# A change to a kernel

A Trainium2 kernel in Tile for eight cores. Each change is traced through the code before it is run; then its result is given, and at the end why.

## The inputs

From the reference program:

~~~python
D_MODEL = 1024
BATCH = 1
SEQ = 2048
DEPTH = 1
CHUNK = 64
Q_BLOCK = 128
EPS = 1e-6
MLA_HEADS = 8
QK_NOPE_DIM = 64
QK_ROPE_DIM = 32
V_HEAD_DIM = 128
Q_LORA_RANK = 384
KV_LORA_RANK = 256
MLA_WIDTH = MLA_HEADS * V_HEAD_DIM
ROPE_THETA = 10000.0
GMLP_GROUPS = 8
GMLP_GROUP_DIM = 128
GMLP_WIDTH = GMLP_GROUPS * GMLP_GROUP_DIM
SPATIAL_BLOCK = 128
D_MIX = MLA_WIDTH + GMLP_WIDTH
IN_SPLITS = (
    Q_LORA_RANK,
    KV_LORA_RANK,
    QK_ROPE_DIM,
    MLA_WIDTH,
    GMLP_WIDTH,
    GMLP_WIDTH,
    GMLP_WIDTH,
)
D_IN = sum(IN_SPLITS)
kernel_name = "hybrid_gmlp_mla_parallel_heads"
_first_inputs = setup_float32
_narrow_inputs = setup_float32
~~~

The reference program's inputs, by name, type and shape, before any split over the cores:

~~~text
x: bfloat16 [1, 2048, 1024]
norm_in_g: bfloat16 [1024]
w_in: bfloat16 [1024, 4768]
q_norm_g: bfloat16 [384]
w_uq: bfloat16 [384, 768]
kv_norm_g: bfloat16 [256]
w_ukv: bfloat16 [256, 1536]
gmlp_ln_g: bfloat16 [1024]
gmlp_ln_b: bfloat16 [1024]
w_spatial: bfloat16 [8, 128, 128]
b_spatial: bfloat16 [8, 128]
out_norm_mla_g: bfloat16 [1024]
out_norm_gmlp_g: bfloat16 [1024]
w_out: bfloat16 [2048, 1024]
final_norm_g: bfloat16 [1024]
~~~

## The kernel

This version passes the check below.

~~~python
import math
import numpy as np
import concourse.bass as bass
from concourse import mybir
from concourse.masks import make_identity
from concourse.libnrt import (
    PhysicalAddress,
    get_dma_mask_from_physical,
    logical_to_physical_core_id,
)
F32 = mybir.dt.float32
F16 = mybir.dt.float16
BF16 = mybir.dt.bfloat16
ACTF = mybir.ActivationFunctionType
ALU = mybir.AluOpType
AX = mybir.AxisListType
D = 1024
SEQ = 2048
EPS = 1e-6
C_KR = 640
C_GM = 672
C_U = 1696
C_V = 2720
C_GG = 3744
F1 = 772
KA = 116
GROUPS = [list(range(8))]
POOL = mybir.EngineType.Pool
SP = mybir.EngineType.SP
def input_shard_spec():
    return {"x": (None, ("core_a", "core_b", "hbm"), None)}
def _angles():
    pos = np.arange(SEQ, dtype=np.float32)
    inv = (np.float32(10000.0) ** (-np.arange(0, 32, 2, dtype=np.float32) / np.float32(32))).astype(np.float32)
    ang = (pos[:, None] * inv[None, :]).astype(np.float32)
    return np.cos(ang), np.sin(ang)
def _rope_cols():
    c, s = _angles()
    t = np.ones((128, SEQ), np.float32)
    t[64:80], t[80:96] = c.T, c.T
    t[96:112], t[112:128] = -s.T, s.T
    return (t * np.float32(1.0 / math.sqrt(96.0))).astype(np.float32)
def _rope_rows():
    c, s = _angles()
    return np.concatenate([c, c, -s, s], axis=1).astype(np.float32)
def _mask_rows():
    t = np.zeros((8, 32, 512), np.float16)
    for i in range(16):
        r, o = i // 2, (i % 2) * 128
        t[r, 4 + i, o:o + 64] = -60000.0
        t[r, 4 + i, 256 + o + 64:256 + o + 128] = 60000.0
    t[:, 0:4, 256:512] = 1.0
    return t
def _peer(arm, to):
    first = arm.logical - arm.logical % 8
    phys = logical_to_physical_core_id(first + to, arm.node_id_4 & 1, trn_type="TRN2")
    pa = PhysicalAddress.from_phys(phys)
    mask = get_dma_mask_from_physical(arm.pa.phys, phys)
    return pa, mask
def kernel(tc, ins, outs):
    nc = tc.nc
    from contextlib import ExitStack
    rope_d = nc.inline_tensor(_rope_cols(), name="rope_c")
    rope2_d = nc.inline_tensor(_rope_rows(), name="rope_r")
    mask_d = nc.inline_tensor(_mask_rows(), name="mask_r")
    x_d = ins["x"].rearrange("o s d -> (o s) d")
    out_d = outs[0].rearrange("o s d -> (o s) d")
    win_d = ins["w_in"].rearrange("(c p) n -> p c n", p=128)
    wuq_d = ins["w_uq"].rearrange("(c p) n -> p c n", p=128)
    wukv_d = ins["w_ukv"].rearrange("(c p) n -> p c n", p=128)
    wout_d = ins["w_out"].rearrange("(c p) n -> p c n", p=128)
    def row(nm):
        return ins[nm].rearrange("(o n) -> o n", o=1)
    st = ExitStack()
    with st:
        sb = st.enter_context(tc.sbuf_pool(name="sb", bufs=1))
        ps = st.enter_context(tc.psum_pool(name="ps", bufs=1))
        BUFS = {"mm": 2, "s": 4, "o": 2}
        def psum(tag, shape, dt, name):
            return ps.tile(shape, dt, tag=tag, bufs=BUFS[tag], name=name)
        def rot(tag, bufs, shape, dt, name):
            return sb.tile(shape, dt, tag=tag, bufs=bufs, name=name)
        def behind(inst, prev):
            tc.add_manual_dep(inst.ins, prev.ins.name,
                              mybir.DependencyInfo(mybir.DependencyClass.NoSync, mybir.DependencyReason.SCHED_ONLY),
                              reason="issue order")
            return inst
        mhalf = sb.tile([128, 2], F32, name="mhalf")
        nc.gpsimd.memset(mhalf[:], -0.5)
        warm = sb.tile([128, 2], F32, name="warm")
        nc.gpsimd.memset(warm[:], 1.0)
        warm2 = sb.tile([128, 2], F32, name="warm2")
        nc.gpsimd.tensor_tensor(out=warm2[:], in0=warm[:], in1=mhalf[:], op=ALU.pow)
        warm3 = sb.tile([128, 2], F32, name="warm3")
        nc.scalar.activation(out=warm3[:], in_=warm[:], func=ACTF.Gelu)
        xt = sb.tile([128, 2, D], BF16, name="xt")
        nc.sync.dma_start(out=xt[:, 0, :], in_=x_d[0:128, :])
        grow = sb.tile([8, 128], BF16, name="grow")
        nc.scalar.dma_start(out=grow[:], in_=ins["norm_in_g"].rearrange("(c p) -> c p", p=128))
        gin = sb.tile([128, 8], F32, name="gin")
        nc.sync.dma_start(out=xt[:, 1, :], in_=x_d[128:256, :])
        idt = sb.tile([128, 128], F16, name="idt")
        make_identity(nc, idt[:])
        heat = sb.tile([128, 512], BF16, name="heat")
        nc.vector.memset(heat[:], 0.0)
        for i in range(10):
            hp_ = psum("mm", [128, 512], F32, "heat_ps")
            hm = nc.tensor.matmul(hp_[:], lhsT=heat[:, 0:128], rhs=heat[:], start=True, stop=True)
            if i > 5:
                behind(hm, gmm)
            if i == 5:
                gps = psum("o", [128, 8], F32, "gps")
                gmm = behind(nc.tensor.matmul(gps[:], lhsT=grow[:], rhs=idt[0:8, 0:8], start=True, stop=True), hm)
        w_lat = rot("w_lat", 1, [128, 8, C_GM], BF16, "w_lat")
        for c0, c1 in ((384, C_GM), (0, 384)):
            for j in range(2):
                nc.sync.dma_start(out=w_lat[:, 4 * j:4 * j + 4, c0:c1], in_=win_d[:, 4 * j:4 * j + 4, c0:c1])
        gL = sb.tile([128, 640], BF16, name="gL")
        nc.sync.dma_start(out=gL[:, 0:384], in_=row("q_norm_g").broadcast_to([128, 384]))
        nc.sync.dma_start(out=gL[:, 384:640], in_=row("kv_norm_g").broadcast_to([128, 256]))
        wukv = rot("p6", 3, [128, 2, 8, 192], BF16, "wukv")
        nc.sync.dma_start(out=wukv[:].rearrange("p c h d -> p c (h d)"), in_=wukv_d)
        wuq = rot("p6", 3, [128, 3, 768], BF16, "wuq")
        nc.sync.dma_start(out=wuq[:], in_=wuq_d)
        pid = nc.gpsimd.partition_id()
        rope = sb.tile([128, 256], F32, name="rope")
        rope2 = sb.tile([128, 2, 64], F32, name="rope2")
        nc.gpsimd.dma_start(out=rope2[:], in_=rope2_d[bass.ds(pid * 256, 256), :].rearrange("(b p) f -> p b f", p=128))
        rope_ld = nc.gpsimd.dma_start(out=rope[:], in_=rope_d[:, bass.ds(pid * 256, 256)])
        def load_cols(tag, name, c0, q=nc.sync, prev=None):
            t = rot(tag, 2, [128, 8, 1024], BF16, name)
            for j in range(2):
                d = q.dma_start(out=t[:, :, j * 512:(j + 1) * 512],
                                in_=win_d[:, :, c0 + j * 512:c0 + (j + 1) * 512])
                if prev is not None:
                    behind(d, prev)
            return t
        gr = sb.tile([32, 128], BF16, name="gr")
        nc.vector.memset(gr[:], 0.0)
        for i, nm in enumerate(("out_norm_mla_g", "out_norm_gmlp_g")):
            nc.sync.dma_start(out=gr[8 * i:8 * i + 8, :], in_=ins[nm].rearrange("(c p) -> c p", p=128))
        w_v = load_cols("wa", "w_v", C_V)
        w_u = rot("wa", 2, [128, 8, 1024], BF16, "w_u")
        nc.sync.dma_start(out=w_u[:, :, 0:512], in_=win_d[:, :, C_U:C_U + 512])
        snd1 = rot("snd1", 1, [128, 8, F1], F16, "snd1")
        rcv1 = sb.tile([128, 8, F1], F16, name="rcv1")
        oneh = sb.tile([128, 4], F32, name="oneh")
        ones1 = sb.tile([128, 1], BF16, name="ones1")
        latn = [sb.tile([128, 768], F16, name=f"latn{i}") for i in range(2)]
        negm = [sb.tile([128, 128], F16, name=f"negm{i}") for i in range(4)]
        for i in range(2):
            nc.vector.memset(latn[i][:, 640:768], 0.0)
        nc.vector.memset(snd1[:, :, 512 + 128:512 + 130], 1.0)
        nc.vector.memset(snd1[:, :, 512 + 258:512 + 260], 1.0)
        nc.vector.tensor_copy(out=oneh[:], in_=idt[:, 96:100])
        nc.vector.memset(ones1[:], 1.0)
        for i in range(4):
            nc.vector.memset(negm[i][:], 0.0)
        idb = sb.tile([128, 128], BF16, name="idb")
        nc.vector.tensor_copy(out=idb[:], in_=idt[:])
        def rsqrt(name, ms, n, prev=None, more=None, eng=nc.gpsimd):
            r_ = sb.tile([128, 2], F32, name=name)
            t_ = rot("rs_t", 4, [128, 2], F32, name + "_t")
            plus = eng.tensor_scalar(out=t_[:, 0:n], in0=ms, scalar1=EPS if more is None else more,
                                     scalar2=None if more is None else EPS, op0=ALU.add,
                                     **({} if more is None else {"op1": ALU.add}))
            inst = nc.gpsimd.tensor_tensor(out=r_[:, 0:n], in0=t_[:, 0:n], in1=mhalf[:, 0:n], op=ALU.pow)
            if prev is not None:
                behind(inst if eng is nc.vector else plus, prev)
            return r_, inst
        yT = sb.tile([128, 8, 256], F16, name="yT")
        sqd = sb.tile([128, 1024], BF16, name="sqd")
        x_pow = None
        for rb in range(2):
            ssx = sb.tile([128, 2], F32, name=f"ssx{rb}")
            nc.scalar.activation(out=sqd[:, 0:512], in_=xt[:, rb, 0:512], func=ACTF.Square, accum_out=ssx[:, 0:1],
                                 scale=1.0 / 32.0)
            nc.vector.scalar_tensor_tensor(out=sqd[:, 512:1024], in0=xt[:, rb, 512:1024], scalar=1.0 / 1024,
                                           in1=xt[:, rb, 512:1024], op0=ALU.mult, op1=ALU.mult, accum_out=ssx[:, 1:2])
            rx, x_pow = rsqrt(f"rx{rb}", ssx[:, 0:1], 1, x_pow, more=ssx[:, 1:2], eng=nc.vector)
            xn = rot("x2", 4, [128, D], F16, f"xn{rb}")
            xs = nc.vector.tensor_scalar(out=xn[:], in0=xt[:, rb, :], scalar1=rx[:, 0:1], scalar2=None, op0=ALU.mult)
            if rb == 0:
                behind(nc.vector.tensor_copy(out=gin[:], in_=gps[:]), xs)
            for c0, c1 in ((0, 5), (5, 8)):
                tp = psum("s", [128, c1 - c0, 128], F16, "xT_ps")
                for c in range(c0, c1):
                    nc.tensor.transpose(tp[:, c - c0, :], xn[:, c * 128:(c + 1) * 128], idt[:])
                dst = yT[:, c0:c1, rb * 128:(rb + 1) * 128]
                if c0 == 0:
                    nc.vector.tensor_tensor(out=dst, in0=tp[:], in1=gin[:, c0:c1].unsqueeze(2).broadcast_to([128, c1, 128]),
                                            op=ALU.mult)
                else:
                    for c in range(c0, c1):
                        nc.scalar.activation(out=dst[:, c - c0, :], in_=tp[:, c - c0, :], func=ACTF.Copy,
                                             scale=gin[:, c:c + 1])
        behind(rope_ld, x_pow)
        mrow = sb.tile([128, 512], F16, name="mrow")
        behind(nc.gpsimd.dma_start(out=mrow[96:128, :], in_=mask_d[bass.ds(pid, 1), :, :].rearrange("o p f -> (o p) f")),
               rope_ld)
        latT = sb.tile([128, 6, 256], F16, name="latT")
        wqa = rot("p6", 3, [128, 3, 8, 128], BF16, "wqa")
        wq4 = wuq[:].rearrange("p c (h d) -> p c h d", h=8)
        wkk = sb.tile([128, 2, 8, 64], BF16, name="wkk")
        lps = {}
        lat_mm = {}
        sslat = {}
        def lat_proj(part, rb, prev=None):
            c0, c1 = (384, 672) if part == "k" else (0, 384)
            lp = lps[part, rb] = psum("mm" if part == "k" else "s", [128, c1 - c0], F32, f"lps_{part}{rb}")
            for c in range(8):
                mm = nc.tensor.matmul(lp[:], lhsT=yT[:, c, rb * 128:(rb + 1) * 128], rhs=w_lat[:, c, c0:c1],
                                      start=(c == 0), stop=(c == 7))
                if prev is not None:
                    behind(mm, prev)
            lat_mm[part, rb] = mm
        def lat_stat(part, rb, prev=None):
            n = 256 if part == "k" else 384
            ss = sslat[part, rb] = sb.tile([128, 1], F32, name=f"ss_{part}{rb}")
            sq = nc.scalar.activation(out=sqd[:, 0:n], in_=lps[part, rb][:, 0:n], func=ACTF.Square, accum_out=ss[:],
                                      scale=1.0 / math.sqrt(n))
            if prev is not None:
                behind(sq, prev)
        def lat_k(rb):
            lps_k, ln_ = lps["k", rb], latn[rb]
            kr = rot("kr", 2, [128, 2, 32], F32, "kr")
            nc.vector.tensor_tensor(out=kr[:, 0, :], in0=lps_k[:, 256:288], in1=rope2[:, rb, 0:32], op=ALU.mult)
            nc.vector.tensor_tensor(out=kr[:, 1, 0:16], in0=lps_k[:, 272:288], in1=rope2[:, rb, 32:48], op=ALU.mult)
            nc.vector.tensor_tensor(out=kr[:, 1, 16:32], in0=lps_k[:, 256:272], in1=rope2[:, rb, 48:64], op=ALU.mult)
            nc.vector.tensor_tensor(out=ln_[:, 704:736], in0=kr[:, 0, :], in1=kr[:, 1, :], op=ALU.add)
            rl, pw = rsqrt(f"rk{rb}", sslat["k", rb][:], 1, x_pow)
            done = nc.vector.scalar_tensor_tensor(out=ln_[:, 384:640], in0=lps_k[:, 0:256], scalar=rl[:, 0:1],
                                                  in1=gL[:, 384:640], op0=ALU.mult, op1=ALU.mult)
            ktp = psum("o", [128, 3, 128], F16, "ktp")
            for c in range(3):
                tr = behind(nc.tensor.transpose(ktp[:, c, :], ln_[:, 384 + c * 128:512 + c * 128], idt[:]),
                            lat_mm["q", rb])
            cp = nc.scalar.copy(out=latT[:, 3:6, rb * 128:(rb + 1) * 128], in_=ktp[:])
            return pw, done, tr, cp
        lat_proj("k", 0)
        lat_proj("k", 1)
        lat_proj("q", 0)
        lat_stat("k", 0)
        lat_stat("k", 1)
        x_pow, lat_done, tr, cp = lat_k(0)
        lat_proj("q", 1, tr)
        lat_stat("q", 0, cp)
        x_pow, lat_done, tr, cp = lat_k(1)
        lat_stat("q", 1)
        behind(nc.vector.tensor_copy(out=wkk[:].rearrange("p c h d -> p (c h) d"),
                                     in_=wukv[:, :, :, 0:64].rearrange("p c h d -> p (c h) d")), lat_done)
        for rb in range(1):
            for j in range(2):
                vps = psum("mm", [128, 4, 128], F32, "vps")
                for c in range(2):
                    nc.tensor.matmul(vps[:], lhsT=latT[:, 3 + c, rb * 128:(rb + 1) * 128],
                                     rhs=wukv[:, c, 4 * j:4 * j + 4, 64:192], start=(c == 0), stop=(c == 1))
                nc.scalar.copy(out=snd1[:, 4 * j:4 * j + 4, 512 + rb * 130:512 + rb * 130 + 128], in_=vps[:])
        for rb in range(2):
            tok = slice(rb * 128, (rb + 1) * 128)
            ln_ = latn[rb]
            rl, x_pow = rsqrt(f"rq{rb}", sslat["q", rb][:], 1, x_pow)
            lat_done = nc.vector.scalar_tensor_tensor(out=ln_[:, 0:384], in0=lps["q", rb][:], scalar=rl[:, 0:1],
                                                      in1=gL[:, 0:384], op0=ALU.mult, op1=ALU.mult)
            qtp = psum("s", [128, 3, 128], F16, "qtp")
            for c in range(3):
                nc.tensor.transpose(qtp[:, c, :], ln_[:, c * 128:(c + 1) * 128], idt[:])
            nc.vector.tensor_copy(out=latT[:, 0:3, tok], in_=qtp[:])
            if rb == 0:
                behind(nc.vector.tensor_copy(out=wqa[:, :, :, 0:96], in_=wq4[:]), lat_done)
        for rb in range(1, 2):
            for j in range(2):
                vps = psum("mm", [128, 4, 128], F32, "vps")
                for c in range(2):
                    nc.tensor.matmul(vps[:], lhsT=latT[:, 3 + c, rb * 128:(rb + 1) * 128],
                                     rhs=wukv[:, c, 4 * j:4 * j + 4, 64:192], start=(c == 0), stop=(c == 1))
                nc.scalar.copy(out=snd1[:, 4 * j:4 * j + 4, 512 + rb * 130:512 + rb * 130 + 128], in_=vps[:])
        behind(nc.gpsimd.tensor_copy(out=wqa[:, :, :, 96:112], in_=wq4[:, :, :, 80:96]), x_pow)
        behind(nc.gpsimd.tensor_copy(out=wqa[:, :, :, 112:128], in_=wq4[:, :, :, 64:80]), x_pow)
        kro = behind(nc.gpsimd.tensor_copy(out=snd1[64:96, :, 256:512],
                                           in_=latT[64:96, 5, :].unsqueeze(1).broadcast_to([32, 8, 256])), x_pow)
        mro = behind(nc.gpsimd.tensor_copy(out=snd1[96:128, :, 256:512],
                                           in_=mrow[96:128, 256:512].unsqueeze(1).broadcast_to([32, 8, 256])), kro)
        for hp in range(4):
            kps = psum("o", [128, 256], F32, "kps")
            for c in range(2):
                nc.tensor.matmul(kps[:], lhsT=wkk[:, c, 2 * hp:2 * hp + 2, :].rearrange("p h d -> p (h d)"),
                                 rhs=latT[:, 3 + c, :], start=(c == 0), stop=(c == 1))
            nc.scalar.copy(out=snd1[0:64, 2 * hp, 256:512], in_=kps[0:64, :])
            nc.scalar.copy(out=snd1[0:64, 2 * hp + 1, 256:512], in_=kps[64:128, :])
        for hp in range(4):
            qps = psum("s", [128, 2, 256], F32, "qps")
            for j in range(2):
                for c in range(3):
                    q_mm = nc.tensor.matmul(qps[:, j, :], lhsT=wqa[:, c, 2 * hp + j, :], rhs=latT[:, c, :],
                                            start=(c == 0), stop=(c == 2))
            hs = slice(2 * hp, 2 * hp + 2)
            nc.vector.tensor_tensor(out=snd1[:, hs, 0:256], in0=qps[:],
                                    in1=rope[:].unsqueeze(1).broadcast_to([128, 2, 256]), op=ALU.mult)
            nc.vector.tensor_tensor(out=snd1[64:96, hs, 0:256], in0=snd1[64:96, hs, 0:256],
                                    in1=snd1[96:128, hs, 0:256], op=ALU.add)
            (nc.vector if hp == 3 else nc.gpsimd).tensor_copy(
                out=snd1[96:128, hs, 0:256], in_=mrow[96:128, 0:256].unsqueeze(1).broadcast_to([32, 2, 256]))
        with tc.collective(replica_groups=GROUPS, shared_outs=[rcv1[:]], sems=1) as cc:
            (recv,) = cc.sems
            inc = cc.remote_dma_broadcast_einops(rcv1[:], snd1[:], remote_sem=recv, rearrange="R p S f -> S p R f")
            cc.wait_inc(recv, inc, acquire=[rcv1[:]])
            sent = cc.last_trigger
        behind(nc.gpsimd.dma_start(out=w_u[:, :, 512:1024], in_=win_d[:, :, C_U + 512:C_U + 1024]), sent)
        w_gg = load_cols("wb", "w_gg", C_GG, nc.gpsimd, sent)
        lng = sb.tile([128, 1024], BF16, name="lng")
        behind(nc.gpsimd.dma_start(out=lng[:], in_=row("gmlp_ln_g").broadcast_to([128, 1024])), sent)
        lnb = sb.tile([128, 1024], BF16, name="lnb")
        behind(nc.gpsimd.dma_start(out=lnb[:], in_=row("gmlp_ln_b").broadcast_to([128, 1024])), sent)
        w_gm = load_cols("wb", "w_gm", C_GM, nc.gpsimd, sent)
        wsp = sb.tile([128, 8, 128], BF16, name="wsp")
        behind(nc.gpsimd.dma_start(out=wsp[:], in_=ins["w_spatial"].rearrange("g t s -> t g s")), sent)
        bsp = sb.tile([128, 1024], BF16, name="bsp")
        behind(nc.gpsimd.dma_start(out=bsp[:], in_=ins["b_spatial"].rearrange("(o g) n -> o (g n)", o=1).broadcast_to([128, 1024])), sent)
        fin = rot("gB", 1, [128, 1024], BF16, "fin")
        behind(nc.gpsimd.dma_start(out=fin[:], in_=row("final_norm_g").broadcast_to([128, 1024])), sent)
        gT_ps = psum("o", [128, 32], BF16, "gT_ps")
        nc.tensor.transpose(gT_ps[:], gr[:], idb[0:32, 0:32])
        gT = sb.tile([128, 32], F32, name="gT")
        nc.vector.tensor_copy(out=gT[:], in_=gT_ps[:])
        OM_G, OG_G = 0, 8
        def gcol(base, c):
            return gT[:, base + c:base + c + 1]
        vh = sb.tile([128, 2, 1024], F16, name="vh")
        for rb in range(2):
            vg = rot("vg", 2, [128, 1024], F16, "vg")
            bst = rot("bst", 2, [128, 2, 6], F32, "bst")
            for j in range(2):
                vp = psum("mm", [128, 512], F32, "vp")
                for c in range(8):
                    mm = nc.tensor.matmul(vp[:], lhsT=yT[:, c, rb * 128:(rb + 1) * 128],
                                          rhs=w_v[:, c, j * 512:(j + 1) * 512], start=(c == 0), stop=(c == 7))
                    if rb == 0 and j == 0:
                        behind(mm, q_mm)
                nc.scalar.activation(out=vg[:, j * 512:(j + 1) * 512], in_=vp[:], func=ACTF.Gelu)
                nc.vector.bn_stats(out=bst[:, j, :], in_=vg[:, j * 512:(j + 1) * 512])
            mv = rot("mv", 2, [128, 2], F32, "mv")
            nc.vector.bn_aggr(out=mv[:], in_=bst[:])
            rv, _ = rsqrt(f"rv{rb}", mv[:, 1:2], 1)
            nc.vector.tensor_scalar(out=vh[:, rb, :], in0=vg[:], scalar1=mv[:, 0:1], scalar2=rv[:, 0:1],
                                    op0=ALU.subtract, op1=ALU.mult)
        uT = sb.tile([128, 8, 256], BF16, name="uT")
        sgm = sb.tile([128, 8, 256], BF16, name="sgm")
        sgg = sb.tile([128, 8, 256], BF16, name="sgg")
        def gate_unit(w_, dst, fn, base, fp):
            up = psum("mm", [128, 2, 256], F32, "up")
            for j in range(2):
                f = fp * 2 + j
                for c in range(8):
                    nc.tensor.matmul(up[:, j, :], lhsT=w_[:, c, f * 128:(f + 1) * 128], rhs=yT[:, c, :],
                                     start=(c == 0), stop=(c == 7))
            if fn is None:
                th = sb.tile([128, 2, 256], F32, name="th")
                nc.scalar.activation(out=th[:], in_=up[:], func=ACTF.Tanh, scale=0.5)
                nc.vector.scalar_tensor_tensor(out=dst[:, 2 * fp:2 * fp + 2, :], in0=th[:], scalar=1.0, in1=up[:],
                                               op0=ALU.add, op1=ALU.mult)
                for j in range(2):
                    f = fp * 2 + j
                    nc.vector.tensor_scalar(out=dst[:, f, :], in0=dst[:, f, :], scalar1=gcol(base, f), scalar2=0.5,
                                            op0=ALU.mult, op1=ALU.mult)
                return None
            act = nc.scalar.activation(out=dst[:, 2 * fp:2 * fp + 2, :], in_=up[:], func=fn)
            if base is not None:
                for j in range(2):
                    f = fp * 2 + j
                    if base == OG_G:
                        nc.gpsimd.tensor_tensor(out=dst[:, f, :], in0=dst[:, f, :],
                                                in1=gcol(base, f).broadcast_to([128, 256]), op=ALU.mult)
                    else:
                        act = nc.scalar.activation(out=dst[:, f, :], in_=dst[:, f, :], func=ACTF.Copy, scale=gcol(base, f))
            return act
        def qsl(p1, qb):
            return rcv1[0:p1, qb // 2, (qb % 2) * 128:(qb % 2) * 128 + 128]
        def ksl(p1, kb):
            return rcv1[0:p1, kb // 2, 256 + (kb % 2) * 128:256 + (kb % 2) * 128 + 128]
        def vsl(kb):
            return rcv1[:, kb // 2, 512 + (kb % 2) * 130:512 + (kb % 2) * 130 + 129]
        nrm = [0]
        def row_max(qb):
            slot = nrm[0] % 4
            ng = negm[nrm[0] // 4]
            nrm[0] += 1
            nk = qb + 1
            nch = (nk + 3) // 4
            mst = rot("mst", 4, [128, 4], F32, "mst")
            for ch in range(nch):
                k0, k1 = ch * 4, min(nk, ch * 4 + 4)
                sp = psum("s", [128, 4, 128], F32, "sp")
                kk = k0
                while kk < k1:
                    if kk + 2 <= k1:
                        n2 = (k1 - kk) // 2
                        rhs = rcv1[0:KA, kk // 2:kk // 2 + n2, 256:512].rearrange("p r (b k) -> p r b k", b=2)
                        nc.tensor.matmul(sp[:, kk - k0:kk - k0 + 2 * n2, :], lhsT=qsl(KA, qb), rhs=rhs,
                                         start=True, stop=True, skip_group_check=True)
                        kk += 2 * n2
                    else:
                        nc.tensor.matmul(sp[:, kk - k0, :], lhsT=qsl(KA, qb), rhs=ksl(KA, kk),
                                         start=True, stop=True, skip_group_check=True)
                        kk += 1
                if nch == 1:
                    nc.vector.tensor_reduce(out=ng[:, 96 + slot:97 + slot], in_=sp[:, 0:k1 - k0, :], axis=AX.XY,
                                            op=ALU.max, negate=True)
                else:
                    nc.vector.tensor_reduce(out=mst[:, ch:ch + 1], in_=sp[:, 0:k1 - k0, :], axis=AX.XY, op=ALU.max)
            if nch > 1:
                nc.vector.tensor_reduce(out=ng[:, 96 + slot:97 + slot], in_=mst[:, 0:nch], axis=AX.X, op=ALU.max,
                                        negate=True)
        def spread_max(grp):
            mt = psum("o", [128, 128], F16, "mt")
            nc.tensor.transpose(mt[:], negm[grp][:], idt[:])
            for i, qb in enumerate(order[4 * grp:4 * grp + 4]):
                nc.scalar.activation(out=rcv1[96:100, qb // 2, (qb % 2) * 128:(qb % 2) * 128 + 128], in_=mt[96:100, :],
                                     func=ACTF.Copy, scale=oneh[96:100, i:i + 1])
        def scores(qb):
            nk = qb + 1
            pT = rot("p6", 3, [128, 16, 128], F16, "pT")
            for ch in range((nk + 3) // 4):
                k0, k1 = ch * 4, min(nk, ch * 4 + 4)
                stp = psum("s", [128, 4, 128], F32, "stp")
                for kb in range(k0, k1):
                    nc.tensor.matmul(stp[:, kb - k0, :], lhsT=ksl(KA, kb), rhs=qsl(KA, qb), start=True, stop=True)
                nc.scalar.activation(out=pT[:, k0:k1, :], in_=stp[:, 0:k1 - k0, :], func=ACTF.Exp)
            return pT
        def values(qb, pT, dst):
            nk = qb + 1
            op_ = psum("o", [128, 129], F32, "o_ps")
            for kb in range(nk):
                nc.tensor.matmul(op_[:], lhsT=pT[:, kb, :], rhs=vsl(kb), start=(kb == 0), stop=(kb == nk - 1))
            rc = rot("rc", 4, [128, 1], F32, "rc")
            nc.vector.reciprocal(out=rc[:], in_=op_[:, 128:129])
            nc.vector.tensor_scalar(out=dst, in0=op_[:, 0:128], scalar1=rc[:], scalar2=None, op0=ALU.mult)
        wsT = sb.tile([128, 8, 128], BF16, name="wsT")
        def spatial():
            wsp_ps = psum("o", [128, 8, 128], BF16, "wsp_ps")
            for g in range(8):
                nc.tensor.transpose(wsp_ps[:, g, :], wsp[:, g, :], idb[:])
            nc.vector.tensor_copy(out=wsT[:], in_=wsp_ps[:])
            nc.vector.memset(wsT[64:128, :, 0:64], 0.0)
            for op, gl in ((ALU.mult, lng), (ALU.add, lnb)):
                for rb in range(2):
                    nc.gpsimd.tensor_tensor(out=vh[:, rb, :], in0=vh[:, rb, :], in1=gl[:], op=op)
        HALF = [[15, 13, 11, 9, 7, 5, 3, 1], [14, 12, 10, 8, 6, 4, 2, 0]]
        ROWS = [1, 0]
        order = HALF[0] + HALF[1]
        units = [(w_u, uT, ACTF.Gelu, None, fp) for fp in range(4)]
        units += [(w_gg, sgg, ACTF.Silu, OG_G, fp) for fp in range(4)]
        units += [(w_gm, sgm, ACTF.Silu if fp < 3 else None, OM_G, fp) for fp in range(4)]
        todo = list(order)
        def one_max():
            row_max(todo.pop(0))
            if nrm[0] in (4, 8, 16):
                spread_max(nrm[0] // 4 - 1)
        for i, u in enumerate(units):
            if i == 11:
                warm4 = sb.tile([128, 2], F32, name="warm4")
                behind(nc.scalar.activation(out=warm4[:], in_=warm[:], func=ACTF.Exp), act)
            act = gate_unit(*u)
            if i == 9:
                spatial()
            for _ in range(0 if i < 1 else 2 if i == 4 else 1):
                one_max()
        w_og = rot("wa", 2, [128, 8, 1024], BF16, "w_og")
        w_om = rot("wa", 2, [128, 8, 1024], BF16, "w_om")
        for j in range(2):
            nc.sync.dma_start(out=w_og[:, j * 4:(j + 1) * 4, :], in_=wout_d[:, 8 + j * 4:8 + (j + 1) * 4, :])
        for j in range(2):
            nc.sync.dma_start(out=w_om[:, j * 4:(j + 1) * 4, :], in_=wout_d[:, j * 4:(j + 1) * 4, :])
        t1 = sb.tile([128, 8, 256], BF16, name="t1")
        sq1 = sb.tile([128, 8, 256], BF16, name="sq1")
        bT = sb.tile([128, 8, 256], BF16, name="bT")
        acc = rot("w_lat", 1, [128, 2, 1024], F32, "acc")
        def mix(g):
            mp = psum("mm", [128, 2, 128], F32, "mp")
            for rb in range(2):
                nc.tensor.matmul(mp[:, rb, :], lhsT=vh[:, rb, g * 128:(g + 1) * 128], rhs=wsT[:, g, :],
                                 start=True, stop=True)
            m1 = rot("m1", 2, [128, 256], BF16, "m1")
            nc.vector.tensor_tensor(out=m1[:].rearrange("p (r t) -> p r t", r=2), in0=mp[:],
                                    in1=bsp[:, g * 128:(g + 1) * 128].unsqueeze(1).broadcast_to([128, 2, 128]),
                                    op=ALU.add)
            nc.vector.tensor_tensor(out=t1[:, g, :], in0=m1[:], in1=uT[:, g, :], op=ALU.mult)
            nc.gpsimd.tensor_tensor(out=sq1[:, g, :], in0=t1[:, g, :], in1=t1[:, g, :], op=ALU.mult)
            nc.vector.tensor_tensor(out=bT[:, g, :], in0=t1[:, g, :], in1=sgg[:, g, :], op=ALU.mult)
        rgs = []
        def gmlp_norm():
            ssg = psum("mm", [128, 2], F32, "ssg")
            for rb in range(2):
                for g in range(8):
                    nc.tensor.matmul(ssg[:, rb:rb + 1], lhsT=sq1[:, g, rb * 128:(rb + 1) * 128], rhs=ones1[:],
                                     start=(g == 0), stop=(g == 7))
            msg = sb.tile([128, 2], F32, name="msg")
            nc.vector.tensor_scalar(out=msg[:], in0=ssg[:], scalar1=1.0 / 1024, scalar2=None, op0=ALU.mult)
            rgs.append(rsqrt("rg", msg[:], 2)[0])
        def gmlp_mm(rb, j):
            op_ = psum("mm", [128, 512], F32, "gout")
            for g in range(8):
                nc.tensor.matmul(op_[:], lhsT=bT[:, g, rb * 128:(rb + 1) * 128],
                                 rhs=w_og[:, g, j * 512:(j + 1) * 512], start=(g == 0), stop=(g == 7))
            return op_
        def gmlp_acc(op_, rb, j):
            return nc.vector.scalar_tensor_tensor(out=acc[:, rb, j * 512:(j + 1) * 512], in0=op_[:],
                                                  scalar=rgs[0][:, rb:rb + 1], in1=xt[:, rb, j * 512:(j + 1) * 512],
                                                  op0=ALU.mult, op1=ALU.add)
        def gmlp_out(rb, j):
            gmlp_acc(gmlp_mm(rb, j), rb, j)
        snd2 = [[sb.tile([128, 128], F16, name=f"snd2_{h}_{i}") for i in range(8)] for h in range(2)]
        rcv2 = [sb.tile([128, 8, 128], F16, name=f"rcv2_{i}") for i in range(2)]
        hout = [rot("x2", 4, [128, 1024], BF16, f"hout{i}") for i in range(2)]
        gath = [rot("wb", 2, [128, 8, 1024], BF16, f"gath{i}") for i in range(2)]
        ov = out_d.rearrange("(r b p) d -> b p r d", b=2, p=128)
        def send_half(cc, h):
            for arm in tc.SwitchCoreId([POOL]):
                me = arm.logical % 8
                for i, qb in enumerate(HALF[h]):
                    pa, mask = _peer(arm, qb // 2)
                    cc.remote_dma(rcv2[h][:, me, :], snd2[h][i][:], remote_sem=cc.sems[h], pid=pa.pnc,
                                  routing_id=pa.rid, dma_engine_mask=mask)
            cc.wait_inc(cc.sems[h], 4 * 16 + 4 * 8, acquire=[rcv2[h][:]])
        def finish_a(h):
            rb = ROWS[h]
            o_ = rcv2[h]
            ss = sb.tile([128, 1], F32, name=f"sso{rb}")
            nc.scalar.activation(out=sqd[:], in_=o_[:].rearrange("p r d -> p (r d)"), func=ACTF.Square,
                                 accum_out=ss[:], scale=1.0 / 32.0)
            rm, _ = rsqrt(f"rm{rb}", ss[:], 1)
            aT = rot("x2", 4, [128, 8, 128], BF16, f"aT{rb}")
            for q in range(2):
                tp = psum("o", [128, 4, 128], F16, "oT_ps")
                for k in range(4):
                    nc.tensor.transpose(tp[:, k, :], o_[:, 4 * q + k, :], idt[:])
                gate = nc.vector.tensor_tensor(out=aT[:, 4 * q:4 * q + 4, :], in0=tp[:],
                                               in1=sgm[:, 4 * q:4 * q + 4, rb * 128:(rb + 1) * 128], op=ALU.mult)
            return rm, aT, gate
        def finish_b(h, rm, aT):
            rb = ROWS[h]
            hh = rot("snd1", 1, [128, 2, 1024], F32, f"hh{rb}")
            sh = sb.tile([128, 3], F32, name=f"ssh{rb}")
            for j, sl in enumerate((slice(0, 512), slice(512, 896), slice(896, 1024))):
                op_ = psum("mm", [128, sl.stop - sl.start], F32, "mout")
                for k in range(8):
                    nc.tensor.matmul(op_[:], lhsT=aT[:, k, :], rhs=w_om[:, k, sl], start=(k == 0), stop=(k == 7))
                nc.vector.scalar_tensor_tensor(out=hh[:, 0, sl], in0=op_[:], scalar=rm[:, 0:1], in1=acc[:, rb, sl],
                                               op0=ALU.mult, op1=ALU.add)
                if j < 2:
                    nc.scalar.activation(out=sqd[:, sl], in_=hh[:, 0, sl], func=ACTF.Square, accum_out=sh[:, j:j + 1],
                                         scale=1.0 / 32.0)
                if j == 0:
                    nc.vector.tensor_tensor(out=hh[:, 1, sl], in0=hh[:, 0, sl], in1=fin[:, sl], op=ALU.mult)
                    cut = sl.stop
            nc.vector.scalar_tensor_tensor(out=sqd[:, sl], in0=hh[:, 0, sl], scalar=1.0 / 1024, in1=hh[:, 0, sl],
                                           op0=ALU.mult, op1=ALU.mult, accum_out=sh[:, 2:3])
            s1 = sb.tile([128, 1], F32, name=f"s1{rb}")
            nc.vector.tensor_scalar(out=s1[:], in0=sh[:, 0:1], scalar1=sh[:, 1:2], scalar2=EPS, op0=ALU.add, op1=ALU.add)
            s2 = sb.tile([128, 1], F32, name=f"s2{rb}")
            total = nc.vector.tensor_tensor(out=s2[:], in0=s1[:], in1=sh[:, 2:3], op=ALU.add)
            rh = sb.tile([128, 1], F32, name=f"rh{rb}")
            nc.gpsimd.tensor_tensor(out=rh[:], in0=s2[:], in1=mhalf[:, 0:1], op=ALU.pow)
            behind(nc.vector.tensor_tensor(out=hh[:, 1, cut:1024], in0=hh[:, 0, cut:1024], in1=fin[:, cut:1024],
                                           op=ALU.mult), total)
            nc.vector.tensor_scalar(out=hout[rb][:, 0:640], in0=hh[:, 1, 0:640], scalar1=rh[:, 0:1], scalar2=None,
                                    op0=ALU.mult)
            nc.scalar.activation(out=hout[rb][:, 640:1024], in_=hh[:, 1, 640:1024], func=ACTF.Copy, scale=rh[:, 0:1])
        def gather(cc, h):
            rb = ROWS[h]
            g = gath[h]
            if h == 0:
                groups = [(q, 0, 1024, cc.sems[2 + i]) for i, q in enumerate(((1,), (4, 5), (2, 3), (6, 7)))]
            else:
                groups = [((q,), 0, 1024, cc.sems[6 + i]) for i, q in enumerate((1, 4, 5, 2, 6, 3, 7))]
            for arm in tc.SwitchCoreId([POOL, SP]):
                me = arm.logical % 8
                if me == 0:
                    nc.sync.dma_start(out=ov[rb][:, 0, :], in_=hout[rb][:])
                    for ranks, lo, hi, sem in groups:
                        cc.wait_inc(sem, sum(16 if k < 4 else 8 for k in ranks), acquire=[g[:, ranks[0]:ranks[-1] + 1, lo:hi]])
                        nc.sync.dma_start(out=ov[rb][:, ranks[0]:ranks[-1] + 1, lo:hi],
                                          in_=g[:, ranks[0]:ranks[-1] + 1, lo:hi])
                else:
                    pa, mask = _peer(arm, 0)
                    for ranks, lo, hi, sem in groups:
                        if me in ranks:
                            cc.remote_dma(g[:, me, lo:hi], hout[rb][:, lo:hi], remote_sem=sem, pid=pa.pnc,
                                          routing_id=pa.rid, dma_engine_mask=mask)
        with tc.collective(replica_groups=GROUPS, shared_outs=[rcv2[0][:], rcv2[1][:], gath[0][:], gath[1][:]],
                           sems=13) as cc:
            gout = [lambda rb=rb, j=j: gmlp_out(rb, j) for rb in (1, 0) for j in range(2)]
            p = scores(order[0])
            for g in range(4):
                mix(g)
            fill = [lambda g=g: mix(g) for g in range(4, 8)] + [one_max, gmlp_norm, one_max, one_max, one_max] + gout[:2]
            for i in range(8):
                pn = scores(order[i + 1])
                for _ in range(2):
                    if fill and i < 7:
                        fill.pop(0)()
                if i == 3:
                    spread_max(2)
                values(order[i], p, snd2[0][i][:])
                p = pn
            send_half(cc, 0)
            for i in range(8, 16):
                pn = scores(order[i + 1]) if i < 15 else None
                values(order[i], p, snd2[1][i - 8][:])
                p = pn
                if i == 9:
                    rm, aT, _ = finish_a(0)
                if i == 10:
                    finish_b(0, rm, aT)
            send_half(cc, 1)
            gather(cc, 0)
            gout[2]()
            last = gmlp_mm(0, 1)
            rm, aT, gate = finish_a(1)
            behind(gmlp_acc(last, 0, 1), gate)
            finish_b(1, rm, aT)
            gather(cc, 1)
~~~

## The check

Each version is built for the chip and then run in the instruction-level simulator with its race detector on. The run must end, and the outputs must be finite and agree with the reference within bounds. A version can fail by a data race, a semaphore race, a deadlock, NaN or inf, wrong values, a read of memory that it has not written, or a refusal by the build. The simulator fills memory that was never written with NaN and refuses most reads of bytes that still belong to an earlier tile. Tile gives a tile its slot at its first write; tiles of one tag take their slots in the order in which the code first writes them, while other ready work may be reordered; a deadlock over slots is found when the kernel is built.

## Change 1, to the kernel above

~~~diff
--- before.py
+++ after.py
@@ -27,6 +27,7 @@
 GROUPS = [list(range(8))]
 POOL = mybir.EngineType.Pool
 SP = mybir.EngineType.SP
+DVE = mybir.EngineType.DVE
 def input_shard_spec():
     return {"x": (None, ("core_a", "core_b", "hbm"), None)}
 def _angles():
@@ -101,7 +102,7 @@
         nc.sync.dma_start(out=xt[:, 1, :], in_=x_d[128:256, :])
         idt = sb.tile([128, 128], F16, name="idt")
         make_identity(nc, idt[:])
-        heat = sb.tile([128, 512], BF16, name="heat")
+        heat = rot("heat", 1, [128, 512], BF16, "heat")
         nc.vector.memset(heat[:], 0.0)
         for i in range(10):
             hp_ = psum("mm", [128, 512], F32, "heat_ps")
@@ -355,7 +356,7 @@
                     nc.tensor.matmul(up[:, j, :], lhsT=w_[:, c, f * 128:(f + 1) * 128], rhs=yT[:, c, :],
                                      start=(c == 0), stop=(c == 7))
             if fn is None:
-                th = sb.tile([128, 2, 256], F32, name="th")
+                th = rot("vg", 2, [128, 2, 256], F32, "th")
                 nc.scalar.activation(out=th[:], in_=up[:], func=ACTF.Tanh, scale=0.5)
                 nc.vector.scalar_tensor_tensor(out=dst[:, 2 * fp:2 * fp + 2, :], in0=th[:], scalar=1.0, in1=up[:],
                                                op0=ALU.add, op1=ALU.mult)
@@ -511,8 +512,9 @@
             gmlp_acc(gmlp_mm(rb, j), rb, j)
         snd2 = [[sb.tile([128, 128], F16, name=f"snd2_{h}_{i}") for i in range(8)] for h in range(2)]
         rcv2 = [sb.tile([128, 8, 128], F16, name=f"rcv2_{i}") for i in range(2)]
-        hout = [rot("x2", 4, [128, 1024], BF16, f"hout{i}") for i in range(2)]
-        gath = [rot("wb", 2, [128, 8, 1024], BF16, f"gath{i}") for i in range(2)]
+        hout = [rot("vg", 2, [128, 1026], BF16, "hout0"), rot("x2", 4, [128, 1024], BF16, "hout1")]
+        early = rot("heat", 1, [128, 512], BF16, "early")
+        gath = [rot("wb", 2, [128, 8, 1026 if i else 1024], BF16, f"gath{i}") for i in range(2)]
         ov = out_d.rearrange("(r b p) d -> b p r d", b=2, p=128)
         def send_half(cc, h):
             for arm in tc.SwitchCoreId([POOL]):
@@ -566,17 +568,60 @@
             nc.vector.tensor_scalar(out=hout[rb][:, 0:640], in0=hh[:, 1, 0:640], scalar1=rh[:, 0:1], scalar2=None,
                                     op0=ALU.mult)
             nc.scalar.activation(out=hout[rb][:, 640:1024], in_=hh[:, 1, 640:1024], func=ACTF.Copy, scale=rh[:, 0:1])
+        def finish_last(cc, h, rm, aT):
+            rb = ROWS[h]
+            hh = rot("snd1", 1, [128, 2, 1024], F32, f"hh{rb}")
+            sh = sb.tile([128, 3], F32, name=f"ssh{rb}")
+            for j, sl in enumerate((slice(0, 512), slice(512, 896), slice(896, 1024))):
+                op_ = psum("mm", [128, sl.stop - sl.start], F32, "mout")
+                for k in range(8):
+                    nc.tensor.matmul(op_[:], lhsT=aT[:, k, :], rhs=w_om[:, k, sl], start=(k == 0), stop=(k == 7))
+                nc.vector.scalar_tensor_tensor(out=hh[:, 0, sl], in0=op_[:], scalar=rm[:, 0:1], in1=acc[:, rb, sl],
+                                               op0=ALU.mult, op1=ALU.add)
+                if j < 2:
+                    nc.scalar.activation(out=sqd[:, sl], in_=hh[:, 0, sl], func=ACTF.Square, accum_out=sh[:, j:j + 1],
+                                         scale=1.0 / 32.0)
+                if j == 0:
+                    nc.vector.tensor_tensor(out=early[:], in0=hh[:, 0, sl], in1=fin[:, sl], op=ALU.mult)
+                    cut = sl.stop
+            for arm in tc.SwitchCoreId([POOL]):
+                me = arm.logical % 8
+                if me:
+                    pa, mask = _peer(arm, 0)
+                    cc.remote_dma(gath[1][:, me, 0:512], early[:], remote_sem=cc.sems[13], pid=pa.pnc,
+                                  routing_id=pa.rid, dma_engine_mask=mask)
+            nc.vector.scalar_tensor_tensor(out=sqd[:, sl], in0=hh[:, 0, sl], scalar=1.0 / 1024, in1=hh[:, 0, sl],
+                                           op0=ALU.mult, op1=ALU.mult, accum_out=sh[:, 2:3])
+            s1 = sb.tile([128, 1], F32, name=f"s1{rb}")
+            nc.vector.tensor_scalar(out=s1[:], in0=sh[:, 0:1], scalar1=sh[:, 1:2], scalar2=EPS, op0=ALU.add, op1=ALU.add)
+            s2 = sb.tile([128, 1], F32, name=f"s2{rb}")
+            total = nc.vector.tensor_tensor(out=s2[:], in0=s1[:], in1=sh[:, 2:3], op=ALU.add)
+            rh = hout[rb][:, 1024:1026].bitcast(F32)
+            nc.gpsimd.tensor_tensor(out=rh, in0=s2[:], in1=mhalf[:, 0:1], op=ALU.pow)
+            behind(nc.vector.tensor_tensor(out=hh[:, 1, cut:1024], in0=hh[:, 0, cut:1024], in1=fin[:, cut:1024],
+                                           op=ALU.mult), total)
+            nc.vector.tensor_scalar(out=hout[rb][:, 512:768], in0=hh[:, 1, 512:768], scalar1=rh, scalar2=None, op0=ALU.mult)
+            nc.scalar.activation(out=hout[rb][:, 768:1024], in_=hh[:, 1, 768:1024], func=ACTF.Copy, scale=rh)
+            nc.vector.tensor_scalar(out=hout[rb][:, 0:512], in0=early[:], scalar1=rh, scalar2=None, op0=ALU.mult)
         def gather(cc, h):
             rb = ROWS[h]
             g = gath[h]
             if h == 0:
                 groups = [(q, 0, 1024, cc.sems[2 + i]) for i, q in enumerate(((1,), (4, 5), (2, 3), (6, 7)))]
             else:
-                groups = [((q,), 0, 1024, cc.sems[6 + i]) for i, q in enumerate((1, 4, 5, 2, 6, 3, 7))]
-            for arm in tc.SwitchCoreId([POOL, SP]):
+                groups = [((q,), 512, 1026, cc.sems[6 + i]) for i, q in enumerate((1, 4, 5, 2, 6, 3, 7))]
+            for arm in tc.SwitchCoreId([POOL, SP, DVE] if h else [POOL, SP]):
                 me = arm.logical % 8
                 if me == 0:
-                    nc.sync.dma_start(out=ov[rb][:, 0, :], in_=hout[rb][:])
+                    nc.sync.dma_start(out=ov[rb][:, 0, :], in_=hout[rb][:, 0:1024])
+                    if h:
+                        cc.wait_inc(cc.sems[13], 3 * 16 + 4 * 8, acquire=[g[:, 1:8, 0:512]])
+                        for (k,), lo, hi, sem in groups:
+                            cc.wait_inc(sem, 16 if k < 4 else 8, acquire=[g[:, k, 512:1026]])
+                            nc.vector.tensor_scalar(out=g[:, k, 0:512], in0=g[:, k, 0:512],
+                                                    scalar1=g[:, k, 1024:1026].bitcast(F32), scalar2=None, op0=ALU.mult)
+                            nc.sync.dma_start(out=ov[rb][:, k, :], in_=g[:, k, 0:1024])
+                        continue
                     for ranks, lo, hi, sem in groups:
                         cc.wait_inc(sem, sum(16 if k < 4 else 8 for k in ranks), acquire=[g[:, ranks[0]:ranks[-1] + 1, lo:hi]])
                         nc.sync.dma_start(out=ov[rb][:, ranks[0]:ranks[-1] + 1, lo:hi],
@@ -585,10 +630,13 @@
                     pa, mask = _peer(arm, 0)
                     for ranks, lo, hi, sem in groups:
                         if me in ranks:
-                            cc.remote_dma(g[:, me, lo:hi], hout[rb][:, lo:hi], remote_sem=sem, pid=pa.pnc,
+                            dst, src = g[:, me, lo:hi], hout[rb][:, lo:hi]
+                            if h:
+                                dst, src = dst.bitcast(mybir.dt.int32), src.bitcast(mybir.dt.int32)
+                            cc.remote_dma(dst, src, remote_sem=sem, pid=pa.pnc,
                                           routing_id=pa.rid, dma_engine_mask=mask)
         with tc.collective(replica_groups=GROUPS, shared_outs=[rcv2[0][:], rcv2[1][:], gath[0][:], gath[1][:]],
-                           sems=13) as cc:
+                           sems=14) as cc:
             gout = [lambda rb=rb, j=j: gmlp_out(rb, j) for rb in (1, 0) for j in range(2)]
             p = scores(order[0])
             for g in range(4):
@@ -618,5 +666,5 @@
             last = gmlp_mm(0, 1)
             rm, aT, gate = finish_a(1)
             behind(gmlp_acc(last, 0, 1), gate)
-            finish_b(1, rm, aT)
+            finish_last(cc, 1, rm, aT)
             gather(cc, 1)
~~~

### Trace

1. Hunks in order. `DVE` is a new engine name. `heat` moves to tag `heat`, one slot. `th` moves to tag `vg` (two slots). `hout[0]` becomes 1026 wide in `vg`; `hout[1]` stays in `x2`. `early` is a new tile in tag `heat`. `gath[1]` grows to 1026 columns in `wb`. `finish_last` is a new body for h = 1, with a remote send of `early` on `cc.sems[13]`. `gather` for h = 1 sends columns 512:1026 as int32, and core 0 scales columns 0:512 on VectorE. `sems` goes from 13 to 14, and the last call becomes `finish_last(cc, 1, rm, aT)`.

2. Which rows use which tile? `ROWS = [1, 0]`, so `finish_b(0, ...)` has rb = 1 and writes `hout[1]`, 1024 wide. `finish_last` has h = 1, rb = 0 and uses `hout[0]`, 1026 wide. `gath[1]` is the one with 1026 columns, and `g = gath[h]` with h = 1 selects it. The index pairs agree, although `hout` goes by row and `gath` by half.

3. Slots of `vg`. First writes come in the order vg (rb 0), vg (rb 1), `th` (unit 11 only, since `fn` is None only at fp = 3), `hout0`. The two vg tiles are last read by the `tensor_scalar` into `vh`. That needs only `mv` and `rv`, so nothing in it waits for `th`. `th` ends with its `scalar_tensor_tensor`. `hout0` is first written in `finish_last`, far later. No holder waits for its successor.

4. Slots of `heat` and `x2`. `heat` is read by the ten warm-up matmuls only, and `early` is first written after them. `x2` now holds xn0, xn1, aT1, hout1 and aT0, one tile fewer than before over four slots, and aT0 replaces a dead xn. Space: `th` frees 2048 B per partition. Each `vg` slot rises from 2048 to 2052 B and each `wb` slot from 16384 to 16416 B, padding aside, so the total falls.

5. Is every byte of `hout[0]` written before it is read? `rh = hout[rb][:, 1024:1026].bitcast(F32)` is written by the Pool `pow`. Columns 512:768 come from VectorE, 768:1024 from ScalarE, and 0:512 from `early`. The sources are `hh[:, 1, 512:1024]`, written by the product under `behind(..., total)` with `cut` = 512 set at j = 0. `hh[:, 1, 0:512]` is never written in this version. Its only possible reader would be the old 0:640 line, and the new line `in0=early[:]` replaces it.

6. Third statistic: after the loop `sl` is 896:1024, and `sh[:, 2:3]` gets its sum there. `sh[:, 0:1]` and `sh[:, 1:2]` come from j = 0 and 1. Together they cover 1024 columns, each scaled by 1/1024.

7. Are the bitcasts aligned? `rh` begins at byte 2048 of its row, a multiple of 4. In `gath[1]` row k starts at 2052·k: k = 1 puts the scalar at 4100, k = 4 at 10256, k = 7 at 16412, all multiples of 4. The sent range starts at 2052·k + 1024, also a multiple of 4, and 514 bf16 elements are 257 int32 words on both sides. The partition pitches are 1026 and 8208 elements, both even. SBUF's alignment rule in the Trainium skill asks for a multiple of the element size, which holds. Sending the scalar's halves as int32 also means that no transfer treats them as bf16 values.

8. Semaphore 13. Seven senders take part, with me = 1..7 under `if me:`. Ranks 1 to 3 are counted at 16 and ranks 4 to 7 at 8, the same per-rank count that the h = 0 waits use. The wait is `3 * 16 + 4 * 8` = 80, and the increments sum to 48 + 32 = 80. Can 80 be met by some other set? It is the full total, so only all seven sends meet it. `sems[6 + i]` for i = 0..6 gives 6 to 12, one sender and one wait each, and index 13 is legal with `sems=14`.

9. Core 0's arm by hand. The first wait acquires `g[:, 1:8, 0:512]`. Trip 1, k = 1: wait for 16, acquire `g[:, 1, 512:1026]`, VectorE multiplies `g[:, 1, 0:512]` by the scalar at 1024:1026, and the sync DMA reads `g[:, 1, 0:1024]`. The multiply needs both acquires and has both. The DMA reads what VectorE wrote, in the same tile, so Tile orders it. Middle trip, k = 2: wait for 16, row 2. Last trip, k = 7: wait for 8, row 7. Rows are disjoint, and the late remote writes to 512:1026 of another row do not touch a row being stored.

10. Is the VectorE instruction legal? It has one bf16 SBUF tensor, one fp32 `[128, 1]` pointer scalar and the output in place. The VectorE page warns about partial overlap in two-port modes, where a later half is written while the earlier one is read. Here input and output name the same bytes exactly, and the scalar lies outside 0:512, so no shifted element is reread.

11. Could peers write `gath[1]` while its slot on core 0 still holds `w_gm`? `early` leaves sooner than the old send did, but inside the same collective, where `gath[1][:]` is listed in `shared_outs`. The collective's opening covers the slot for any send within it, and send 13 is inside. `early` itself is not overwritten after the send; the later read for `hout` is only a read.

12. Deadlock across cores? Core 0's Pool arm in `finish_last` is empty and sends nothing. Core 0 waits in `gather(cc, 0)` for the peers' `hout[1]`. The peers compute that from `rcv2[0]`, whose sends core 0 issued in `send_half(cc, 0)` earlier. `send_half(cc, 1)` also precedes both gathers. No peer waits for anything that core 0 does later. On a peer, the Pool send of `early` needs VectorE's j = 0 product, which does not need the later Pool `pow`. No cycle forms. How the builder treats an empty arm, or a VectorE arm that is empty on peers, is not shown.

13. Values: a peer's columns 0:512 are bf16(hh·fin) times rh, rounded to bf16 again. That adds one bf16 rounding, a few parts in a thousand. Scaling by rh after the product gives the same formula. `early` is not an accumulator output, and the `accum_out` targets remain F32.

14. Core 0's own rows: `ov[rb][:, 0, :]` reads `hout[rb][:, 0:1024]`, 1024 columns for both halves, and the scalar tail is never stored.

15. Weighing. No printed line yields a certain fault. The riskiest new access is VectorE's in-place scaling of remotely written `g[:, k, 0:512]`. It is closed by `cc.wait_inc(cc.sems[13], 3 * 16 + 4 * 8, acquire=[g[:, 1:8, 0:512]])` together with the per-rank acquire of 512:1026. What remains is builder behaviour on the empty arm and the bitcast remote transfer. The forecast is a pass.

Verdict before the run: it passes the check (chance of passing: 79 in 100).

### Result

The version passed the check.

## Why change 1 passed

A near version produced NaN or inf:

~~~text
concourse.bass_interp.WorkerFailure: Worker process crashed during simulation: 2 (exit code 1), 4 (exit code 1), 7 (exit code 1)
Worker 2 raised bass_rust.NonfiniteError: hout0_932 has 1 nan elements, 0.0015199416342412452%
(The other workers' errors are in this exception's `raised`, and on stderr.)
~~~

From that version to this one:

~~~diff
--- before.py
+++ after.py
@@ -631,5 +631,8 @@
                     for ranks, lo, hi, sem in groups:
                         if me in ranks:
-                            cc.remote_dma(g[:, me, lo:hi], hout[rb][:, lo:hi], remote_sem=sem, pid=pa.pnc,
+                            dst, src = g[:, me, lo:hi], hout[rb][:, lo:hi]
+                            if h:
+                                dst, src = dst.bitcast(mybir.dt.int32), src.bitcast(mybir.dt.int32)
+                            cc.remote_dma(dst, src, remote_sem=sem, pid=pa.pnc,
                                           routing_id=pa.rid, dma_engine_mask=mask)
         with tc.collective(replica_groups=GROUPS, shared_outs=[rcv2[0][:], rcv2[1][:], gath[0][:], gath[1][:]],
~~~

The easiest place to break was the fp32 scalar riding at the end of a bf16 row. `rh = hout[rb][:, 1024:1026].bitcast(F32)` puts `rh` in two bf16 elements, and the sent range is 512:1026. A low half of an fp32 value is arbitrary mantissa bits; read as bf16, those bits can have an all-ones exponent and a non-zero fraction, which is NaN.

The near version sent `hout[rb][:, lo:hi]` uncast. Its message names `hout0_932` with 1 NaN, 0.0015199416342412452%. One element in 128 × 514 = 65792 is that percentage, so the checked view is exactly the 512:1026 source. The message does not give the column, but a NaN in columns 512:1024 or in the scalar's high half would have reached the outputs of the passing version, which differs in these lines only and whose outputs are finite, so the NaN sits in the scalar's low half.

The differing line, `dst.bitcast(mybir.dt.int32), src.bitcast(mybir.dt.int32)`, moves the same bytes as 257 words per partition, and integer words have no NaN. The rule, that a transferred source is checked for non-finite values in the view's dtype, comes from the message and this differing line, not from a skill page. At the far end, `scalar1=g[:, k, 1024:1026].bitcast(F32)` reads the scalar as fp32 again. Whether the uncast copy would harm a chip: not run.

The trace in hindsight. The forecast was right. Step 7 decided it: the halves go as int32, so "no transfer treats them as bf16 values", and its 257 words, 4100, 10256 and 16412 recount correctly. Step 15 nevertheless named the in-place scaling as the riskiest access and left the bitcast transfer as a doubt. Step 11's "The collective's opening covers the slot" rests on builder behaviour that is not printed. Step 12 left the treatment of arms that are empty for an engine open; the pass settles that doubt, the bitcast transfer and the reuse of the slot for the simulator only. In steps 9 and 12 a `cc.wait_inc` executes nothing and holds no engine: core 0's later accesses to the acquired bytes wait for the count. The counts of 16, 16 and 8 in step 9 stand, and so does the conclusion of step 12.

To carry over. When a change packs an fp32 value into a bf16 tile and sends the row, check the dtype of the view at the transfer as well as at the write and the read. In this simulator a half of a finite fp32 value can count as a bf16 NaN.
